# A change to a kernel

A Trainium2 kernel in Tile. Each change is traced through the code before it is run; then its result is given, and at the end why.

## The inputs

From the reference program:

~~~python
D_MODEL = 2048
BATCH = 1
SEQ = 512
DEPTH = 1
CTX_LEN = 256
GRID_W = 64
N_DIR = 2
MIX_WIDTH = D_MODEL
GLA_HEADS = 4
GLA_WIDTH = MIX_WIDTH // 2
GLA_DV = GLA_WIDTH // GLA_HEADS
GLA_DK = GLA_DV // 2
GLA_LR = 16
GLA_NORMALIZER = 16.0
MLSTM_HEADS = 4
MLSTM_WIDTH = MIX_WIDTH - GLA_WIDTH
MLSTM_DV = MLSTM_WIDTH // MLSTM_HEADS
MLSTM_DK = MLSTM_DV // 2
CHUNK = 64
D_FF = 128 * ((8 * D_MODEL // 3 + 127) // 128)
CONV_K = 3
EPS = 1e-6
PROJ_SIZES = (GLA_HEADS * GLA_DK, GLA_HEADS * GLA_DK, GLA_WIDTH, GLA_WIDTH, GLA_LR,
              MLSTM_HEADS * MLSTM_DK, MLSTM_HEADS * MLSTM_DK, MLSTM_WIDTH, MLSTM_WIDTH,
              N_DIR * 2 * MLSTM_HEADS)
PROJ_WIDTH = sum(PROJ_SIZES)
PROJ_SPLITS = tuple(int(s) for s in np.cumsum(PROJ_SIZES)[:-1])
kernel_name = 'hymba_gla_mlstm_convffn_prefix_block'
_drawn_inputs = setup_inputs
def setup_inputs(seed: int = 0) -> dict:
    key = jax.random.key(seed)
    ks = jax.random.split(key, 20)
    f32 = jnp.float32
    L = DEPTH
    def nrm(k, shape, s):
        return jax.random.normal(k, shape, f32) * s
    gate_base = jnp.array([0.0, 3.0], f32)[None, None, :, None]
    return {
        'x': nrm(ks[0], (BATCH, SEQ, D_MODEL), 1.0),
        'c': nrm(ks[1], (BATCH, D_MODEL), 1.0),
        'ctx': nrm(ks[2], (BATCH, CTX_LEN, D_MODEL), 1.0),
        'c_ctx': nrm(ks[3], (D_MODEL,), 1.0),
        'w_mod': nrm(ks[4], (L, D_MODEL, 6 * D_MODEL), D_MODEL ** -0.5),
        'b_mod': nrm(ks[5], (L, 6 * D_MODEL), 0.01),
        'g_norm1': 1.0 + nrm(ks[6], (L, D_MODEL), 0.05),
        'g_norm2': 1.0 + nrm(ks[7], (L, D_MODEL), 0.05),
        'w_in': nrm(ks[8], (L, D_MODEL, PROJ_WIDTH), D_MODEL ** -0.5),
        'gla_w_lr': nrm(ks[9], (L, N_DIR, GLA_LR, GLA_HEADS * GLA_DK), GLA_LR ** -0.5),
        'gla_b_lr': nrm(ks[10], (L, N_DIR, GLA_HEADS * GLA_DK), 0.1),
        'mlstm_b_gate': gate_base + nrm(ks[11], (L, N_DIR, 2, MLSTM_HEADS), 0.1),
        'gla_g_norm': 1.0 + nrm(ks[12], (L, GLA_DV), 0.05),
        'mlstm_g_norm': 1.0 + nrm(ks[13], (L, MLSTM_DV), 0.05),
        'w_out': nrm(ks[14], (L, MIX_WIDTH, D_MODEL), MIX_WIDTH ** -0.5),
        'w_up': nrm(ks[15], (L, D_MODEL, 2 * D_FF), D_MODEL ** -0.5),
        'conv_w': nrm(ks[16], (L, CONV_K, CONV_K, D_FF), 1.0 / CONV_K),
        'conv_b': nrm(ks[17], (L, D_FF), 0.01),
        'w_down': nrm(ks[18], (L, D_FF, D_MODEL), D_FF ** -0.5),
        'g_final': 1.0 + nrm(ks[19], (D_MODEL,), 0.05),
    }
def setup_inputs(seed=0):
    import zlib
    import numpy as np
    out = dict(_drawn_inputs(seed))
    spreads = {}
    factors = {'b_mod': 2.802,
     'gla_b_lr': 2.848,
     'gla_g_norm': 3.113,
     'mlstm_g_norm': 4.485,
     'conv_b': 21.515}
    for name, (base, spread) in spreads.items():
        noise = np.random.default_rng([zlib.crc32(name.encode()), seed]).standard_normal(out[name].shape)
        drawn = base * np.exp(spread * noise) if base else spread * noise
        out[name] = __import__('jax').numpy.asarray(drawn.astype(out[name].dtype))
    for name, factor in factors.items():
        out[name] = (out[name] * factor).astype(out[name].dtype)
    return out
~~~

## The kernel

This version passes the check below. Parts that the changes do not touch are left out, as marked.

~~~python
from contextlib import ExitStack
import numpy as np
import concourse.bacc as bacc
import concourse.bass as bass
import concourse.tile as tile
from concourse import mybir
from concourse._compat import with_exitstack
from concourse.bass_utils import run_bass_kernel_spmd
F32 = mybir.dt.float32
F32R = mybir.dt.float32r
BF16 = mybir.dt.bfloat16
U8 = mybir.dt.uint8
# ... lines 13 to 15 left out
P = 128
HW = 256
D = 2048
KT = D // P
KP = KT // 2
T = 512
TJ = T // P
TC = 256
CJ = TC // P
H = 4
DK = 128
DV = 256
# ... lines 28 to 31 left out
SCALE = DK ** -0.5
DECAY = 1.0 / 16.0
OFF = 192
HEAD = 256
EVEN = (0,)
# ... lines 37 to 42 left out
C_SA = C_SEG + T
C_ID = C_SA + 96
C_ONE = C_ID + P
C_LO = C_ONE + 1
C_END = C_LO + 2
# ... lines 48 to 74 left out
def block_kernel(ctx: ExitStack, tc: tile.TileContext, a: dict, out: bass.AP):
    nc = tc.nc
    V, S, G, PE = nc.vector, nc.scalar, nc.gpsimd, nc.tensor
    def pool(stack, name, bufs=1, space=None, waits="pool"):
        if space is None:
            return stack.enter_context(tc.tile_pool(name=name, bufs=bufs, reuse_waits=waits))
        return stack.enter_context(tc.tile_pool(name=name, bufs=bufs, space=space, reuse_waits=waits))
    def sub(o, x, y):
        V.tensor_tensor(out=o, in0=x, in1=y, op=ALU.subtract)
    def mul(o, x, y):
        return V.tensor_tensor(out=o, in0=x, in1=y, op=ALU.mult).ins
    def add(o, x, y):
        V.tensor_tensor(out=o, in0=x, in1=y, op=ALU.add)
    cast = [None]
    def split(hi, lo, x):
        cast[0] = S.copy(hi, x).ins
        return V.tensor_tensor(out=lo, in0=x, in1=hi.bitcast(F32), op=ALU.subtract).ins
    pinned = [False]
    def mm(*args, **kw):
        ins = PE.matmul(*args, **kw)
        if pinned[0]:
            tc.keep_in_program_order(ins)
    def tr(*args):
        ins = PE.transpose(*args)
        if pinned[0]:
            tc.keep_in_program_order(ins)
    def mm3(o, ah, al, bh, bl, start, stop, **kw):
        mm(o, ah, bh, start=start, stop=False, **kw)
        mm(o, ah, bl, start=False, stop=False, **kw)
        mm(o, al, bh, start=False, stop=stop, **kw)
    keep = pool(ctx, "keep")
    cst = keep.tile([P, C_END + 4], F32, name="cst")
# ... lines 107 to 109 left out
    eps, gate_shift = cst[:, C_END : C_END + 1], cst[:, C_END + 1 : C_END + 4]
    modc = {n: keep.tile([P, KT], F32, name=f"mod{n}") for n in (2, 3, 4, 5)}
    V.memset(eps, EPS)
    yp = pool(ctx, "yp")
    st_a = ExitStack()
    wraw = pool(st_a, "wraw", 4)
    mod_raw = []
    mods_done = set()
    mod_turn = [0]
    crow = [None]
    whi = pool(st_a, "whi", 2)
    wlo = pool(st_a, "wlo", 2)
    actp = pool(st_a, "actp")
    st_p = ExitStack()
    psA = pool(st_p, "psA", 6, PSUM)
# ... lines 125 to 130 stand in the diff
    ones = cst[:, C_ONE : C_ONE + 1].to_broadcast([P, P])
    gn1, gn2, gnf, gnh = cols[:, 0:16], cols[:, 16:32], cols[:, 128:144], cols[:, 144:148]
    bmod = cols[:, 32:128]
    def acc(name, shape=(P, T)):
        return (banks8[0] if banks8 else psA).tile(list(shape), F32, name=name, tag="acc")
    def psb(name, shape=(P, T)):
        return banks8[0].tile(list(shape), F32, name=name, tag="acc") if banks8 else \
            psB.tile(list(shape), F32, name=name, tag="psb")
    def ytile(k, name, shape=(P, T), dtype=F32):
        return yp.tile(list(shape), dtype, name=name, tag=f"y{k}")
    def acttile(k, part, name):
        return actp.tile([P, T], F32R, name=name, tag=f"a{part}{k}")
    last_rsqrt = [None, None]
    def mean_rsqrt(s, n, v, t, o):
        S.activation(t, s, AF.Ln, scale=1.0 / n, bias=eps[0 : s.shape[0], :])
        V.tensor_scalar(out=v, in0=s, scalar1=1.0 / n, scalar2=EPS, op0=ALU.mult, op1=ALU.add)
        last_rsqrt[0] = S.activation(o, t, AF.Exp, scale=-0.5).ins
        V.scalar_tensor_tensor(out=t, in0=o, scalar=-0.5, in1=o, op0=ALU.mult, op1=ALU.mult)
        mul(t, t, v)
        last_rsqrt[1] = V.scalar_tensor_tensor(out=o, in0=t, scalar=1.5, in1=o, op0=ALU.add, op1=ALU.mult).ins
# ... lines 151 to 159 left out
    def load_raw(src, name, n=2, w=512):
        raw = wts[0].tile([P, n, w], F32, name=f"raw_{name}", tag="raw")
        nc.sync.dma_start(raw, src)
        return raw
    def shifted_tile(pl, shape, dtype, by, pad=0, **kw):
        n = int(np.prod(shape[1:]))
        x = pl.tile([shape[0], n + max(by, pad) // 4], dtype, **kw)[:, by // 4 : by // 4 + n]
        return x.rearrange("p (a b) -> p a b", b=shape[2]) if len(shape) == 3 else x
    def split_new(x, name, shape, at=1, by=0):
        pad = HEAD if wts[at] is whi else 0
        hi = shifted_tile(wts[at], [P, *shape], F32R, by, pad, name=f"hi_{name}", tag=f"hi{at}")
        lo = shifted_tile(wts[at + 1], [P, *shape], F32R, by, pad, name=f"lo_{name}", tag=f"lo{at}")
        parted[0] = split(hi, lo, x)
        return hi, lo
    def load_split(src, name, n=2, w=512, queue=(), by=0, at=1):
        raw = load_raw(src, name, n, w)
        with tc.high_priority(), behind(queue):
            parts = split_new(raw, name, (n, w), at, by)
        fill()
        return parts
    def behind(queue):
        stack = ExitStack()
        for ins in queue:
            stack.enter_context(tc.issue_after(ins))
        return stack
    def load_sums(src, name, queue=()):
        x = load_raw(src, name).rearrange("p a (b c) -> p (a b) c", c=HW)
        s = wts[5].tile([P, 4, HW], F32, name=f"sum_{name}", tag="sum")
        with tc.high_priority(), behind(queue):
            plain = split_new(x[:, 0:3, :], f"a{name}", (3, HW), 3)
            add(s[:, 0:2, :], x[:, 0:3:2, :], x[:, 3:4, :].to_broadcast([P, 2, HW]))
            add(s[:, 2, :], s[:, 1, :], x[:, 0, :])
            add(s[:, 3, :], s[:, 2, :], x[:, 1, :])
            sums = split_new(s, f"b{name}", (4, HW))
        return plain, sums
    def unit_steps(src, name, xh, xl, accs, kps=range(KP), queue={}, by=0):
        n = len(accs)
        for kp in kps:
            wh, wl = load_split(src[kp], f"{name}_{kp}", w=P * n, queue=queue.get(kp, ()), by=0 if kp in EVEN else by)
            for i in range(n):
                for kk in range(2):
                    k = 2 * kp + kk
                    mm3(accs[i], wh[:, kk, P * i : P * i + P], wl[:, kk, P * i : P * i + P],
                        xh[k], xl[k], k == 2 * kps[0], k == 2 * kps[-1] + 1)
                yield 1.36
    def unit(src, name, xh, xl, n=4):
        accs = [acc(f"{name}_{i}") for i in range(n)]
        for _ in unit_steps(src, name, xh, xl, accs):
# ... lines 208 to 213 left out
            while debt > 0:
                took = next(steps, None)
                if took is None:
                    debt = 0.0
                    break
                debt -= took
    def mod_load(region, n):
        raws = []
        for q in range(4):
# ... lines 223 to 235 stand in the diff
        return bank, rows
    def mod_cols(region, n, bank, rows):
        pt = bank[:, 256:512].rearrange("p (b c) -> p b c", b=2)
        for b in range(2):
            tr(pt[:, b, :], rows[:, P * b : P * b + P], ident)
        ks = slice(2 * n, 2 * n + 2)
        o = (scol if region == 1 else shcol)[:, ks, :]
        with tc.high_priority():
            V.tensor_reduce(out=o, in_=pt.rearrange("p b (g c) -> p b c g", g=4)[:, :, 0:2, :], axis=mybir.AxisListType.X,
                            op=ALU.add)
            finish_cols(region, n)
    def finish_cols(region, n):
        ks = slice(2 * n, 2 * n + 2)
        o = (scol if region == 1 else shcol)[:, ks, :]
        if region == 1:
            for k in (2 * n, 2 * n + 1):
                V.tensor_scalar(out=scol[:, k, :], in0=scol[:, k, :], scalar1=bp1[:, k : k + 1],
                                scalar2=gn1[:, k : k + 1], op0=ALU.add, op1=ALU.mult)
        else:
            add(o, o, bmod[:, ks].unsqueeze(2).to_broadcast([P, 2, 2]))
    def mod_tile(name):
        if mod_raw:
            return mod_raw[-1].tile([P, 2, T], F32, name=name, tag="raw")
        mod_turn[0] ^= 1
        return wtile(name, ("sc", "qi")[mod_turn[0]], 2, T)
    def mod_chunk(region, k, i):
        name = f"m{region}_{k}_{i}"
        raw = mod_tile(f"raw_{name}")
        nc.sync.dma_start(raw, a["w_mod2"][i, region - 2, k])
        x = raw.rearrange("p a b -> p (a b)")
        at = 2 * (KT * (region - 2) + k) + i
        with tc.issue_after(parted[0]):
            V.scalar_tensor_tensor(out=x, in0=x, scalar=1.0, in1=crow[0], op0=ALU.mult, op1=ALU.mult,
                                   accum_out=mtot[:, at : at + 1])
    def mod_end(region):
        mods_done.add(region)
# ... lines 272 to 280 left out
        crow[0] = accp.tile([P, KP * P], F32, name=f"crow{i}", tag="sums")
        spread(crow[0], i)
    both_rows = [None]
    def last_rows(i):
        both_rows[0] = hcp.tile([P, 2, KP * P], F32, name=f"rows{i}", tag="hc67")
        for n in range(2):
            spread(both_rows[0][:, n, :], 2 * n + i)
    def last_load(i, r):
        raws = []
        for n in range(2):
            raws.append(mraw.tile([P, KP * P], F32, name=f"raw_n{i}{r}{n}", tag="raw"))
            nc.sync.dma_start(raws[n], a["w_mod0"][i, r, n])
        return raws
    def last_sums(i, r, raws, step):
        n, c = step // 2, step % 2
        at = 8 * r + 4 * n + 2 * c + i
        o = raws[n] if c else tmp.tile([P, KP * P], BF16, name=f"none{i}{r}{n}", tag="sq")
        V.scalar_tensor_tensor(out=o, in0=raws[n], scalar=1.0, in1=both_rows[0][:, c, :], op0=ALU.mult,
                               op1=ALU.mult, accum_out=mtot[:, at : at + 1])
    def last_end():
        ks = slice(KT - 2, KT)
        m = mtot[:, 0:16].rearrange("p (r n c i) -> p r n c i", r=2, n=2, c=2)
        for r, o in enumerate((shcol, scol)):
            add(o[:, ks, :], m[:, r, :, :, 0], m[:, r, :, :, 1])
        finish_cols(0, KP - 1)
        finish_cols(1, KP - 1)
    def mod_fillers(regions):
        fillers.append(lambda: mod_row(0))
        for i in range(2):
            for region in regions:
                fillers.extend(lambda r=region, k=k, i=i: mod_chunk(r, k, i) for k in range(KT))
                if i:
                    fillers.append(lambda r=region: mod_end(r))
            if i == 0:
                fillers.extend([lambda: mod_row(1)] + [lambda: None] * 4)
    def project_chunk(kp, wh, wl, o, g, first=0, last=KT - 1):
        ks = list(enumerate((2 * kp, 2 * kp + 1)))
# ... lines 318 to 324 stand in the diff
                for kk, k in ks:
                    mm3(o[:, b, :], hx[0][k][:, js], hx[1][k][:, js], wh[:, kk, 256:], wl[:, kk, 256:],
                        k == first and b == 0, k == last, skip_group_check=True)
# ... lines 328 to 334 stand in the diff
            rate[0] = 1.25 if h > H else 0
            wh, wl = load_split(a["w_heads"][h, kp], f"h{h}_{kp}", by=OFF)
            for g in range(6):
                project_chunk(kp, wh, wl, banks[g], g)
                yield (1.36, 1.36, 1.44, 1.44, 1.04, 1.04)[g]
    def early_group(kp, g, w, sums):
        ps = psb(f"a1_{kp}_{g}", BANKS[g])
        project_chunk(kp, *w, ps, g, 2 * kp, 2 * kp + 1)
        o = old = sums[g]
        if g < 4 and kp in (0, EARLY):
            pl, tag = (actp, f"ah{KT - 4 + g}") if kp == 0 else (yp, f"y{4 + g}")
            o = sums[g] = pl.tile(list(BANKS[g]), F32, name=f"e{kp}_{g}", tag=tag)
        scale = SCALE if g == 0 else 1.0
        with tc.high_priority():
            if kp == 0:
                S.activation(o, ps, AF.Copy, scale=scale)
            else:
                return V.scalar_tensor_tensor(out=o, in0=ps, scalar=scale, in1=old, op0=ALU.mult, op1=ALU.add).ins
    def early_pair(w, sums):
        (wh, wl), ps = w, [psb(f"a1_0_{g}", BANKS[g]) for g in range(2)]
        for n, (ws, xs) in enumerate(((wh, hx[0]), (wl, hx[0]), (wh, hx[1]))):
            for k in range(2):
                for g in range(2):
                    mm(ps[g], ws[:, k, P * g : P * g + P], xs[k], start=(n == 0 and k == 0), stop=(n == 2 and k == 1))
        for g in range(2):
            sums[g] = actp.tile(list(BANKS[g]), F32, name=f"e0_{g}", tag=f"ah{KT - 4 + g}")
            with tc.high_priority():
                S.activation(sums[g], ps[g], AF.Copy, scale=SCALE if g == 0 else 1.0)
    early_both = []
    def silu_rows():
        cr = [tmp.tile([2 * KT, P], F32, name=f"cr{i}", tag="rows") for i in range(2)]
        nc.sync.dma_start(cr[0], a["c_row"])
        S.activation(cr[1], cr[0], AF.Exp, scale=-1.0)
        V.tensor_scalar(out=cr[1], in0=cr[1], scalar1=1.0, scalar2=None, op0=ALU.add)
# ... lines 369 to 420 stand in the diff
            what = turns.get((kp, half))
            if what and g < 4:
                last_sums(*what, lasts[what], g)
            if what == (1, 0) and g == 4:
                last_end()
# ... lines 426 to 446 stand in the diff
                    ins = modulate(kp + 1, "xc")
# ... lines 448 to 467 stand in the diff
    glr = states.tile([98, T + TC], F32R, name="glr")
    acol = states.tile([P, 2, CJ + TJ, H], F32, name="acol")
    thr = states.tile([P, 2, TJ, H], F32, name="thr")
    gcol = states.tile([P, 2, TJ, H], F32, name="gcol")
    wc = states.tile([P, 2, CJ + 2 * TJ - 2, H], F32, name="wc")
    pick = states.tile([96, 128], F32R, name="pick")
    negg = [states.tile([36, T], F32R, name=f"neg{p}") for p in "hl"]
    bg = states.tile([36, 16], F32, name="bg")[:, 0:2]
# ... lines 476 to 481 stand in the diff
    hc = ([], [])
    late_hc = []
    EARLY = 4
    st_0 = ExitStack()
    xp = pool(st_0, "xp")
    tmp = pool(st_0, "tmp0", 2)
    mraw = pool(st_0, "mraw", 7)
    cact = xp.tile([P, KT, 32], F32, name="cact")
    cv = xp.tile([P, 32], F32, name="cv")
    ce = xp.tile([P, 32], F32, name="ce")
    bp1 = xp.tile([P, KT], F32, name="bp1")
# ... lines 493 to 506 stand in the diff
    V.reciprocal(out=ce, in_=ce)
    V.memset(cact, 0.0)
    mul(cact[:, :, 0], cv[:, 0:16], ce[:, 0:16])
    mul(cact[:, :, 1], cv[:, 16:32], ce[:, 16:32])
    V.tensor_scalar(out=bp1, in0=bmod[:, 16:32], scalar1=1.0, scalar2=None, op0=ALU.add)
    def stream_rstd(xs, o, name, n):
        tot = xp.tile([P, T], F32, name=f"sq_{name}", tag="sqs")
        for k, x in enumerate(xs):
            if k == 0:
                sq = tot
            elif len(xs) == KT:
                tag = f"ah{1 + k}" if k < 11 else f"al{k - 9}"
                sq = actp.tile([P, T], F32, name=f"sq_{name}{k}", tag=tag)
            else:
                sq = tmp.tile([P, T], F32, name=f"sq_{name}{k}", tag="sq")
            S.activation(sq, x, AF.Square)
            if k:
                add(tot, tot, sq)
        ps = psb(f"ss_{name}", (P, n))
        for i in range(0, T, n):
            mm(ps, ones, tot[:, i : i + n], start=(i == 0), stop=(i + n == T))
        var = tmp.tile([P, n], F32, name=f"var_{name}", tag="sq")
# ... lines 529 to 534 stand in the diff
            return V.scalar_tensor_tensor(out=lo, in0=x, scalar=shcol[:, k, c : c + 1], in1=hi.bitcast(F32), op0=ALU.add,
                                          op1=ALU.subtract).ins
        ks = (2 * n, 2 * n + 1)
        for k in ks:
            if "x" in streams:
                V.scalar_tensor_tensor(out=xl[k], in0=xl[k], scalar=scol[:, k, 0:1], in1=rl, op0=ALU.mult, op1=ALU.mult)
            if "c" in streams:
# ... lines 542 to 559 stand in the diff
        for k in (2 * n, 2 * n + 1):
            if not 4 <= k < 8:
                S.activation(xl[k], xl[k], AF.Identity, bias=shcol[:, k, 0:1])
    pinned[0] = True
    first, early_sums = project_first()
    pinned[0] = False
    wsm = xp.tile([P, KT, 32], F32, name="wsm", tag="sqs")
    nc.sync.dma_start(wsm, a["w_small"])
    early_w = early_both[0][0:98, :, DK + DV :]
    nc.sync.dma_start(early_w, a["w_lr"][0])
    nc.sync.dma_start(bg, a["b_gate"])
    mskf = mraw.tile([P, len(LEVELS), P], F32, name="mskf", tag="raw")
    nc.sync.dma_start(mskf, a["masks"])
    V.tensor_copy(msk, mskf)
    with tc.issue_after(parted[0]):
        V.tensor_copy(glr[96:98, :], cst[96:98, C_ONE : C_ONE + 1].to_broadcast([2, T + TC]))
    pickf = mraw.tile([96, 128], F32, name="pickf", tag="raw")
    nc.sync.dma_start(pickf, a["picks"])
    V.tensor_copy(pick, pickf)
    gm = [ytile(i, f"gm{i}", (P, n)) for i, n in enumerate((T, TC))]
    def small_rows(i):
        c0, n = ((0, T), (T, TC))[i]
        ps = psb(f"glr{c0}", (96, n))
        mm(ps, cc(C_SA, 96), gm[i], start=True, stop=True)
        o = glr[0:96, c0 : c0 + n]
        with tc.high_priority():
            S.copy(o, ps)
            V.scalar_tensor_tensor(out=o, in0=o.bitcast(F32), scalar=cc(C_LO, 1, 96), in1=ps, op0=ALU.mult, op1=ALU.add)
    def split_rows(wlr, raw):
        S.copy(wlr, raw)
        V.scalar_tensor_tensor(out=wlr, in0=wlr.bitcast(F32), scalar=cc(C_LO + 1, 1, 98), in1=raw,
                               op0=ALU.mult, op1=ALU.add)
    early_wlr = ytile(14, "wlr0", (P, 2, DK), F32R)[0:98]
    pinned[0] = True
    for c0, n, hs, m in ((0, T, hx, gm[0]), (T, TC, hc, gm[1])):
        ps = psb(f"gm{c0}", (P, n))
# ... lines 596 to 639 left out
        S.activation(t, t, AF.Exp, scale=-1.0)
        S.activation(t, t, AF.Ln, bias=1.0)
        V.scalar_tensor_tensor(out=o, in0=ps, scalar=0.0, in1=t, op0=ALU.min, op1=ALU.subtract)
# ... lines 643 to 658 left out
    def gla_prep(h, out):
        wlr = early_wlr
        if h:
            raw = wtile(f"wlraw{h}", "wlraw", 2, DK)[0:98]
# ... lines 663 to 666 left out
        t = wtile(f"lt{h}", "tmp", 2, T)
# ... lines 668 to 674 left out
        def scans():
# ... lines 676 to 682 left out
            for d in range(2):
                at = P * d + (P - 1) * (1 - d)
# ... lines 685 to 691 left out
        ps = psb(f"cdec{h}", (P, CJ, 2, DK))
# ... lines 693 to 697 left out
        ps = psb(f"csum{h}", (P, 2, CJ, DK))
# ... lines 699 to 711 left out
    def crossed(ex, b, fwd):
        n = T // (2 * b)
        at, step = (b, T - b) if fwd else (0, T + b)
# ... lines 715 to 730 left out
    def gla(h, pair, qk, v, kn, vn, yT, prep, fill, after, pending, first=iter(())):
# ... lines 732 to 737 left out
        ps = psb(f"sd{h}", (P, TJ))
        for j in range(TJ):
            mm(ps[:, j : j + 1], scd[:, j, :], cst[:, C_ONE : C_ONE + 1], start=True, stop=True)
        V.scalar_tensor_tensor(out=scd, in0=ident.unsqueeze(1).to_broadcast([P, TJ, P]), scalar=2.0,
                               in1=ps.unsqueeze(2).to_broadcast([P, TJ, P]), op0=ALU.mult, op1=ALU.mult)
# ... lines 743 to 745 left out
        for lv, b in enumerate(LEVELS):
# ... lines 747 to 756 left out
            for i in range(TJ):
                js = slice(P * i, P * i + P)
# ... lines 759 to 770 left out
            if lv == 1:
# ... lines 772 to 784 left out
                for d in range(2):
                    for i in range(TJ - 1):
                        S.activation(kt[d][:, i, :], bt[d][:, P * (i + d) : P * (i + d) + P], AF.Exp, scale=-DECAY,
                                     bias=ends[:, 0, d, i : i + 1])
# ... lines 789 to 813 left out
        junk = wtile(f"junk{h}", "kn", DV)
        ob = wtile(f"ob{h}", "tmp", TJ, DV)
        for j in (1, 2, 0, 3):
            po = psb(f"po{h}_{j}", (P, DV))
            js = slice(P * j, P * j + P)
# ... lines 819 to 826 left out
    def ml_gates(end):
        W = T + TC
        rows = [slice(32 * d, 32 * d + H) for d in range(2)]
# ... lines 830 to 897 left out
    def mlstm(h, _, qk, v, kn, vn, yT):
# ... lines 899 to 906 left out
        qs = wtile(f"qs{h}", "tmp", 2, T)
        pd = []
        for d in range(2):
            rows = slice(32 * d, 32 * d + H)
# ... lines 911 to 916 left out
            for i in range(TJ):
                js = slice(P * i, P * i + P)
# ... lines 919 to 927 left out
        ps = psb(f"ktt{h}", (P, TJ, P))
# ... lines 929 to 943 left out
        ps = psb(f"s{h}", (P, TJ, P))
        for i in range(TJ):
            js = slice(P * i, P * i + P)
# ... lines 947 to 958 left out
        junk = wtile(f"junk{h}", "kn", DV)
        ob = wtile(f"ob{h}", "la", TJ, DV)
        for j in range(TJ):
            for d in range(2):
                po = psb(f"po{h}_{j}{d}", (P, DV + 2))
                js = slice(P * j, P * j + P)
# ... lines 965 to 979 left out
        for _ in finish(h, ob, ssq, yT):
# ... lines 981 to 999 left out
        tiles = ([], (q, k), [v[:, b, :] for v in (v0, v1) for b in range(2)],
                 [e[:, 0:DK] for e in c], [e[:, DK:] for e in c])
# ... lines 1002 to 1016 left out
    tiles = evict(0, first)
# ... lines 1018 to 1026 left out
        for _ in steps:
# ... lines 1028 to 1036 left out
    mod_raw.append(pool(st_3, "mraw3", 4, waits="tile"))
# ... lines 1038 to 1054 left out
    def residual(k, ps, gate, sl=slice(0, T)):
# ... lines 1056 to 1059 left out
    def square(k, sums, pl, tag, sl=slice(0, T), apart=True):
        n = sl.stop - sl.start
        first = not sums
# ... lines 1063 to 1069 left out
        for _ in range(n):
            mm(o, ones, x, start=True, stop=True)
    def token_rstd(sums, pl, name, n=T, idle=0):
        nj = n // P
        ps = psb(f"ps_{name}", (P, nj))
# ... lines 1075 to 1090 left out
    bare, pre = (st_r.enter_context(tc.tile_pool(name=n, bufs=1, side="right")) for n in ("bare", "pre"))
    bh, bl, gate_w = [], [], {}
    for k in range(4):
        for part, name in ((bh, "h"), (bl, "l")):
            part.append(bare.tile([P, T], F32R, name=f"b{name}{k}", tag=f"{name}{k}"))
    bare.tile([P, 56], F32, name="bare_end")
    def gate_raw(kp):
        return load_raw(a["w_up3"][0][kp], f"ug0_{kp}", w=384)
    for kp in range(2, 7):
# ... lines 1100 to 1103 left out
    def bare_tile(k):
        sk = modc[4][:, k : k + 1]
        S.activation(bh[k], x2[k], AF.Copy, scale=sk)
        V.scalar_tensor_tensor(out=bl[k], in0=x2[k], scalar=sk, in1=bh[k].bitcast(F32), op0=ALU.mult, op1=ALU.subtract)
    def gate_product(i, kp, kk, xh, xl, start=False, stop=False):
        wh, wl = (w[:, kk, P * i : P * i + P] for w in gate_w[kp])
        mm3(gate_accs[i], wh, wl, xh, xl, start, stop, skip_group_check=True)
# ... lines 1111 to 1129 left out
    for kp in range(2):
        raw = gate_raw(kp)
        with tc.high_priority():
            gate_w[kp] = split_new(raw, f"ug0_{kp}", (2, 384))
        for kk in range(2):
# ... lines 1135 to 1138 left out
            else:
                V.scalar_tensor_tensor(out=shift_w, in0=raw[:, kk, :], scalar=bk, in1=shift_w, op0=ALU.mult, op1=ALU.add)
# ... lines 1141 to 1144 left out
    with tc.high_priority():
# ... lines 1146 to 1148 left out
    ps = psb("ps_shift", (P, 3))
    for i in range(3):
        mm(ps[:, i : i + 1], shift_w[:, P * i : P * i + P], cst[:, C_ONE : C_ONE + 1], start=(i == 0), stop=(i == 2),
           skip_group_check=True)
    S.copy(gate_shift, ps)
    with tc.high_priority():
        r2 = next(root)
        r2s = bare.tile([P, T], F32, name="r2s", tag="h0")
        S.copy(r2s, r2)
    for i in range(3):
        for kk in range(2):
            gate_product(i, 1, kk, bh[2 + kk], bl[2 + kk], stop=kk == 1)
# ... lines 1161 to 1165 left out
    wts[:] = [pool(ctx, n, b, waits="tile")
              for n, b in (("mraw", 4), ("mhi", 2), ("mlo", 2), ("ahi", 2), ("alo", 2), ("msum", 2))]
    even = pool(ctx, "even", waits="tile")
    ahead = {(p, j): even.tile([P, 4, HW], F32R, name=f"bq{p}{j}", tag=f"b{p}q{j}") for p in "hl" for j in EVEN}
    fp = pool(ctx, "fp", waits="tile")
    cwt = fp.tile([P, NF, 9], F32, name="cwt")
    cbt = fp.tile([P, 152], F32, name="cbt")[:, 0:NF]
    pads = fp.tile([P, 4, ROWS + 2, GW + 2], F32, name="pads")
    bp = {"q": pool(ctx, "bq", waits="tile")}
# ... lines 1175 to 1182 stand in the diff
    def kept(bi):
        tc.keep_in_program_order(bi)
    def weigh(k):
        return V.scalar_tensor_tensor(out=x2[k], in0=x2[k], scalar=modc[4][:, k : k + 1], in1=r2, op0=ALU.mult, op1=ALU.mult)
    def upper(k):
        return S.activation(h2[0][k], x2[k], AF.Identity, bias=modc[3][:, k : k + 1])
    def lower(k):
        return V.scalar_tensor_tensor(out=h2[1][k], in0=x2[k], scalar=modc[3][:, k : k + 1], in1=h2[0][k].bitcast(F32),
                                      op0=ALU.add, op1=ALU.subtract)
    def settle(i):
        return V.tensor_tensor(out=gate_accs[i], in0=gate_accs[i], in1=r2s, op=ALU.mult)
    with tc.high_priority():
# ... lines 1195 to 1200 left out
        for k in [*range(8, KT), *range(4)]:
            weigh(k)
            ins = upper(k).ins
            normed[k] = ins, lower(k).ins
    def half(k, i):
        return x2[k][:, HW * i : HW * i + HW]
    def rest(j):
        return half(4 * (j // 2) + 2, j % 2)
    def token_sums(j):
        k0, k1 = 2 * j, 2 * j + 1
        for k in (k0, k1):
            S.activation(x2[k], x2[k], AF.Identity, bias=modc[3][:, k : k + 1])
        sub(half(k0, 0), half(k0, 1), half(k0, 0))
        sub(half(k0, 1), half(k0, 1), half(k1, 1))
        sub(half(k1, 1), half(k1, 1), half(k0, 0))
        split(flat(bt[0][j][:, 0:2, :]), flat(bt[1][j][:, 0:2, :]), x2[k0])
        sub(rest(j), half(k1, 1), half(k1, 0))
        split(bt[0][j][:, 2, :], bt[1][j][:, 2, :], half(k1, 1))
# ... lines 1219 to 1226 left out
        ps = [acc(f"{name}_{n}", (P, 2, HW)) for n in range(7)]
        for kp in range(KP):
# ... lines 1229 to 1238 left out
    def four(ps, name, put, spare=()):
# ... lines 1240 to 1257 left out
    def up_gate(q):
        if q == 0:
# ... lines 1260 to 1266 left out
            with tc.high_priority():
                for i, ps in enumerate(gate_accs):
                    S.activation(pads[:, i, 1 : ROWS + 1, 1 : GW + 1], ps.rearrange("p (r c) -> p r c", c=GW), AF.Identity,
                                 bias=gate_shift[:, i : i + 1])
# ... lines 1271 to 1304 left out
        ps = seven(a["w_up4"][2 * q - 1], f"uv{q}", queue)
# ... lines 1306 to 1319 left out
    def down_block(q, blk, by_f=False):
# ... lines 1321 to 1323 left out
        ws = {}
        for pair in [fs[:odd]] * odd + [fs[p : p + 2] for p in range(odd, len(fs), 2)]:
            wh, wl = load_split(a["w_down"][blk][:, pair[0] : pair[0] + len(pair), :], f"d{pair[0]}_{blk}", n=len(pair),
                                at=1 if len(pair) == 2 else 3)
# ... lines 1328 to 1356 left out
    banks8.append(pool(ctx, "psM", 8, PSUM, waits="tile"))
# ... lines 1358 to 1361 left out
    for _ in unit_steps(a["w_up3"][1], "uv0", *h2, accs, [*range(2, KP), 0, 1], {2: normed[15], 3: normed[3]}, by=OFF):
        pass
    for i, ps in enumerate(accs):
# ... lines 1365 to 1390 left out
    class Late:
        at = {}
        def tile(self, shape, dtype, name, tag):
            n = self.at.setdefault(tag, len(self.at))
            return ytile((n + 8) % 16, name, shape, dtype)
# ... lines 1396 to 1410 left out
    for n, f in enumerate(fs):
        raw = wts[0].tile([P, T], F32, name=f"raw_dl{f}", tag="raw")
        wh, wl = (shifted_tile(bp["t"], (P, T), F32R, 512 - 2 * OFF, name=f"dl{part}{f}", tag=f"b{part}t{n}") for part in "hl")
# ... lines 1414 to 1458 left out
        for at, (n, i) in enumerate(order):
# ... lines 1460 to 1480 left out
        for _ in scaled(1, r3):
# ... lines 1482 to 1515 left out
    for row in range(0, 96, 32):
# ... lines 1517 to 1532 left out
def build(nc, arrays):
    ins = {k: nc.dram_tensor(f"in_{k}", v.shape, mybir.dt.from_np(v.dtype), kind="ExternalInput").ap()
# ... lines 1535 to 1544 left out
~~~

## The check

Each version is built for the chip and then run in the instruction-level simulator with its race detector on. The run must end, and the outputs must be finite and agree with the reference within bounds. A version can fail by a data race, a semaphore race, a deadlock, NaN or inf, wrong values, a read of memory that it has not written, or a refusal by the build. The simulator fills memory that was never written with NaN and refuses most reads of bytes that still belong to an earlier tile. Tile gives a tile its slot at its first write; tiles of one tag take their slots in the order in which the code first writes them, while other ready work may be reordered; a deadlock over slots is found when the kernel is built.

## Change 1, to the kernel above

~~~diff
--- before.py
+++ after.py
@@ -125,6 +125,8 @@
     psB = pool(st_p, "psB", 2, PSUM)
     wts = [wraw, whi, wlo]
     banks8 = []
+    def flat(x):
+        return x.rearrange("p a b -> p (a b)")
     def cc(off, n=P, p=P):
         return cst[0:p, off : off + n]
     ident = cc(C_ID)
@@ -223,13 +225,15 @@
             raws.append((wraw if q == 3 else mraw).tile([P, 4, 256], F32, name=f"raw_m{region}_{n}_{q}", tag="raw"))
             nc.sync.dma_start(raws[q], a["w_mod1"][region, n, q])
         return raws
-    def mod_rows(region, n, raws):
+    def mod_rows(region, n, raws, between=None):
         bank = psb(f"ps_m{region}_{n}")
         ps = bank[:, 0:256]
         for q in range(4):
             for g in range(4):
                 mm(ps[32 * g : 32 * g + 32, :], cact[:, 4 * q + g, :], raws[q][:, g, :],
                    start=(q == 0), stop=(q == 3), skip_group_check=True)
+            if between and q < 3:
+                between()
         rows = tmp.tile([P, 256], F32, name=f"rows_m{region}_{n}", tag="rows")
         with tc.high_priority():
             S.copy(rows, ps)
@@ -318,7 +322,7 @@
         if g < 2:
             c = slice(P * g, P * g + P)
             for kk, k in ks:
-                mm3(o, wh[:, kk, c], wl[:, kk, c], hx[0][k], hx[1][k], k == first, k == last)
+                mm3(o, wh[:, kk, c], wl[:, kk, c], hx[0][k], hx[1][k], k == first, k == last, skip_group_check=True)
         elif g < 4:
             for b in range(2):
                 js = slice(P * (2 * g - 4 + b), P * (2 * g - 3 + b))
@@ -328,7 +332,8 @@
         else:
             js = slice(P * (g - 4), P * (g - 3))
             for kk, k in ks:
-                mm3(o, hc[0][k][:, js], hc[1][k][:, js], wh[:, kk, P:], wl[:, kk, P:], k == first, k == last)
+                mm3(o, hc[0][k][:, js], hc[1][k][:, js], wh[:, kk, P:], wl[:, kk, P:], k == first, k == last,
+                    skip_group_check=True)
     BANKS = [(P, T)] * 2 + [(P, 2, DV)] * 2 + [(P, DK + DV)] * 2
     def project_steps(h, banks):
         for kp in range(KP):
@@ -369,52 +374,109 @@
         V.reciprocal(out=cr[1], in_=cr[1])
         mul(cr[1], cr[0], cr[1])
         nc.gpsimd.dma_start(crow_d, cr[1])
+    def idle(n):
+        ps = psb("idle")
+        for _ in range(n):
+            mm(ps, flat(cact[:, 0:4, :]), flat(cact), start=True, stop=True)
+    def bare(n, streams):
+        for k in (2 * n, 2 * n + 1):
+            for x, c, o in ((xl[k], 0, hx), (xc[k], 1, hc)):
+                if "xc"[c] in streams:
+                    token_tiles(k, c)
+                    sk = scol[:, k, c : c + 1]
+                    S.activation(o[0][k], x, AF.Copy, scale=sk)
+                    V.scalar_tensor_tensor(out=o[1][k], in0=x, scalar=sk, in1=o[0][k].bitcast(F32), op0=ALU.mult,
+                                           op1=ALU.subtract)
+    def columns(js):
+        for j in js:
+            junk = tmp.tile([P, P], F32, name=f"diag{j}", tag="rows")
+            V.scalar_tensor_tensor(out=junk, in0=rstd[:, P * j : P * j + P], scalar=1.0, in1=ident, op0=ALU.mult,
+                                   op1=ALU.mult, accum_out=rcol[:, j : j + 1])
+    def scale_first(banks, sums, stream):
+        if stream == "x":
+            for o in (*sums[0:2], *banks[0:2]):
+                mul(o, o, rl)
+        for o in (sums, banks):
+            for j in range(TJ) if stream == "x" else range(TJ, TJ + CJ):
+                part = o[2 + j // 2][:, j % 2, :] if stream == "x" else o[j]
+                S.activation(part, part, AF.Copy, scale=rcol[:, j : j + 1])
+    first_bias = {}
+    def first_shifts(ws):
+        V.tensor_copy(cact[:, 0:2, 0:2], shcol[:, 0:2, :])
+        ps = psb("ps_first", (P, 256))
+        for k in range(2):
+            for g in range(4):
+                mm(ps[32 * g : 32 * g + 32, :], cact[:, k, :], ws[1 - g // 2][:, k, 256 * (g % 2) : 256 * (g % 2) + 256],
+                   start=(k == 0), stop=(k == 1), skip_group_check=True)
+        rows = tmp.tile([P, 256], F32, name="rows_first", tag="rows")
+        with tc.high_priority():
+            S.copy(rows, ps)
+        nc.gpsimd.dma_start(brow_d, rows)
+        for h in (0, 1):
+            o = first_bias[h] = mraw.tile([P, KP * P], F32, name=f"bias{h}", tag="raw")
+            def row(half, c, at, n, dims):
+                base = (32 * (2 * (1 - h) + half) + c) * 256
+                nc.gpsimd.dma_start(o[:, at : at + n], bass.AP(brow_d.tensor, brow_d.offset + base + (P if n == P else 0), dims))
+            row(0, 0, 640, 2, [[1, P], [P, 2]])
+            row(1, 0, 384, 256, [[0, P], [1, 256]])
+            row(0, 1, 0, P, [[0, P], [1, P]])
+            row(1, 1, P, 256, [[0, P], [1, 256]])
+    def shift_first(banks, sums):
+        o = first_bias[1][:, 640:641]
+        V.tensor_scalar(out=o, in0=o, scalar1=SCALE, scalar2=None, op0=ALU.mult)
+        for h, xs in ((0, banks), (1, sums)):
+            b = first_bias[h]
+            for i in range(2):
+                S.activation(xs[i], xs[i], AF.Identity, bias=b[:, 640 + i : 641 + i])
+            for i in range(2):
+                add(xs[2 + i], xs[2 + i], b[:, 384:640].unsqueeze(1).to_broadcast([P, 2, DV]))
+            for i in range(2):
+                add(xs[4 + i], xs[4 + i], b[:, 0:384])
     def project_first():
         banks = [acc(f"a0_{g}", BANKS[g]) for g in range(6)]
         both = accp.tile([P, CJ, T], F32, name="e0_c", tag="sums")
         early_both.append(both)
         sums = [None] * 4 + [both[:, j, 0 : DK + DV] for j in range(CJ)]
-        for k in range(14):
-            mm(banks[5], xl[k][:, 0:P], xl[k][:, 0 : DK + DV], start=True, stop=True)
+        w1 = load_split(a["w_heads"][1, 0], "h1_0", by=OFF)
+        load_tokens(range(2))
+        nc.sync.dma_start(xcp[0], a["ctxT"][0])
+        w0 = load_split(a["w_heads"][0, 0], "h0_0", by=OFF)
+        load_tokens(range(2, KT))
+        raws = {r: mod_load(r, 1) for r in (1, 0)}
+        idle(4)
+        rows = mod_rows(1, 0, first_mod, lambda: idle(1))
+        idle(1)
+        mod_cols(1, 0, *rows)
+        with tc.high_priority():
+            bare(0, "x")
+            bare(0, "c")
+        idle(3)
+        early_pair(w1, sums)
+        for g in range(2, 6):
+            early_group(0, g, w1, sums)
+        for g in range(2):
+            project_chunk(0, *w0, banks[g], g, 0, 1)
+        w1 = load_split(a["w_heads"][1, 1], "h1_1", by=OFF)
+        for j in range(1, KT // 2):
+            nc.sync.dma_start(xcp[j], a["ctxT"][j])
+        w0_raw = load_raw(a["w_heads"][0, 1], "h0_1")
         stream_rstd(xl, rl, "l", T)
-        for r in (1, 0):
-            mod_cols(r, 0, *mod_rows(r, 0, mod_load(r, 0)))
-        w1, w0 = (load_split(a["w_heads"][h, 0], f"h{h}_0", by=OFF) for h in (1, 0))
-        for j in range(KT // 2):
-            nc.sync.dma_start(xcp[j], a["ctxT"][j])
-        raws = {r: mod_load(r, 1) for r in (1, 0)}
-        with tc.high_priority():
-            ins = modulate(0, "x")
-        for _ in range(6):
-            mm(banks[5][:, 0:P], ones, rl[:, 0:P], start=True, stop=True)
-        early_pair(w1, sums)
-        for g in range(2, 4):
-            early_group(0, g, w1, sums)
-        project_chunk(0, *w0, banks[0], 0)
+        for g in range(2, 5):
+            project_chunk(0, *w0, banks[g], g, 0, 1)
         rows = mod_rows(1, 1, raws[1])
-        project_chunk(0, *w0, banks[1], 1)
+        project_chunk(0, *w0, banks[5], 5, 0, 1)
         mod_cols(1, 1, *rows)
-        with tc.high_priority(), tc.issue_after(ins):
-            stream_rstd([x.rearrange("p a b -> p (a b)") for x in xcp], rc, "c", TC)
-            ins = modulate(0, "c")
-        for g in range(2, 4):
-            project_chunk(0, *w0, banks[g], g)
         rows = mod_rows(0, 1, raws[0])
-        early_group(0, 4, w1, sums)
+        idle(1)
         mod_cols(0, 1, *rows)
-        early_group(0, 5, w1, sums)
-        with tc.issue_after(ins):
-            modulate(1, "xc")
-        w1 = load_split(a["w_heads"][1, 1], f"h1_1", by=OFF)
+        with tc.high_priority():
+            modulate(1, "x")
+            columns(range(TJ))
+            scale_first(banks, sums, "x")
         for r in (1, 0):
             raws[r] = mod_load(r, 2)
-        nc.sync.dma_start(cst[:, 0:C_ID], a["consts"][:, 0:C_ID])
-        project_chunk(0, *w0, banks[4], 4)
-        rows = mod_rows(1, 2, raws[1])
-        project_chunk(0, *w0, banks[5], 5)
-        mod_cols(1, 2, *rows)
-        shifted(0)
-        loads = {(1, 1): (0, 1), (2, 0): (0, 0), (3, 0): (1, 1), (3, 1): (1, 0)}
+        idle(3)
+        loads = {(2, 0): (0, 1), (2, 1): (0, 0), (3, 0): (1, 1), (3, 1): (1, 0)}
         turns = {(2, 1): (0, 1), (3, 0): (0, 0), (4, 0): (1, 1), (4, 1): (1, 0)}
         lasts = {}
         def last_step(kp, half, g):
@@ -426,21 +488,42 @@
         for kp in range(1, KP):
             if kp == 1:
                 silu_rows()
-                last_rows(0)
             for g in range(6):
-                if g == 5 and kp + 1 < KP - 1:
+                if g == 5 and 1 < kp < KP - 2:
                     rows = mod_rows(0, kp + 1, raws[0])
+                if kp == 1 and g == 2:
+                    with tc.high_priority():
+                        stream_rstd([x.rearrange("p a b -> p (a b)") for x in xcp], rc, "c", TC)
+                        modulate(1, "c")
+                        columns(range(TJ, TJ + CJ))
+                        scale_first(banks, sums, "c")
+                if kp == 2 and g == 2:
+                    rows = mod_rows(1, 3, raws[1])
                 ins = early_group(kp, g, w1, sums)
                 with tc.issue_after(ins):
                     last_step(kp, 0, g)
+                if kp == 2 and g == 2:
+                    mod_cols(1, 3, *rows)
                 if g == 2:
                     with tc.issue_after(ins):
-                        w0 = load_split(a["w_heads"][0, kp], f"h0_{kp}", by=OFF)
-                    if kp + 2 < KP - 1:
-                        raws[1] = mod_load(1, kp + 2)
+                        if kp == 1:
+                            with tc.high_priority():
+                                w0 = split_new(w0_raw, "h0_1", (2, 512), by=OFF)
+                        else:
+                            w0 = load_split(a["w_heads"][0, kp], f"h0_{kp}", by=OFF)
+                    if kp == 2:
+                        raws[0] = mod_load(0, 3)
                     if (kp, 0) in loads:
                         lasts[loads[kp, 0]] = last_load(*loads[kp, 0])
-            if kp + 1 < KP:
+                    if 1 < kp < KP - 3:
+                        raws[1] = mod_load(1, kp + 2)
+                    if kp == KP - 3:
+                        raws[2] = mod_load(0, 0)
+                        again = mraw.tile([P, 2, TC], F32, name="xc_again", tag="raw")
+                        nc.sync.dma_start(again, a["ctxT"][0])
+                        xc[0:2] = [again[:, i, :] for i in range(2)]
+                        first_w = {h: load_raw(a["w_heads"][h, 0], f"b{h}") for h in (1, 0)}
+            if kp > 1 and kp + 1 < KP:
                 if kp + 1 < KP - 1:
                     mod_cols(0, kp + 1, *rows)
                 with tc.issue_after(ins):
@@ -448,20 +531,45 @@
             if kp == 3:
                 last_rows(1)
             shifted(kp)
+            if kp == KP - 1:
+                with tc.high_priority():
+                    shift_first(banks, sums)
             for g in range(6):
-                if g == 3 and kp + 2 < KP - 1:
+                if g == 3 and 1 < kp < KP - 3:
                     rows = mod_rows(1, kp + 2, raws[1])
+                if kp == 1 and g in (2, 4):
+                    r = 2 - g // 2
+                    rows = mod_rows(r, 2, raws[r])
+                if kp == KP - 3 and g == 1:
+                    rows = mod_rows(0, 0, raws[2])
                 project_chunk(kp, *w0, banks[g], g)
                 with tc.issue_after(ins):
                     last_step(kp, 1, g)
+                if kp == 1 and g in (2, 4):
+                    mod_cols(2 - g // 2, 2, *rows)
                 if g == 2 and kp + 1 < KP:
                     w1 = load_split(a["w_heads"][1, kp + 1], f"h1_{kp + 1}", by=OFF)
-                    if kp + 2 < KP - 1:
+                    if kp == 1:
+                        raws[1] = mod_load(1, 3)
+                        with tc.issue_after(ins):
+                            last_rows(0)
+                        nc.sync.dma_start(cst[:, 0:C_ID], a["consts"][:, 0:C_ID])
+                    elif kp + 2 < KP - 1:
                         raws[0] = mod_load(0, kp + 2)
                     if (kp, 1) in loads:
                         lasts[loads[kp, 1]] = last_load(*loads[kp, 1])
-                if g == 3 and kp + 2 < KP - 1:
+                if g == 3 and 1 < kp < KP - 3:
                     mod_cols(1, kp + 2, *rows)
+                if kp == KP - 3 and g == 2:
+                    mod_cols(0, 0, *rows)
+                    with tc.issue_after(ins):
+                        modulate(0, "xc")
+                    shifted(0)
+                if kp == KP - 3 and g == 5:
+                    first_shifts(first_w)
+            if kp == 1:
+                with tc.high_priority():
+                    ins = modulate(2, "xc")
         return banks, sums
     st_h = ExitStack()
     states = pool(st_h, "states")
@@ -476,6 +584,7 @@
     accp = pool(st_h, "accp")
     dram = ctx.enter_context(tc.tile_pool(name="dram", bufs=1, space=bass.MemoryType.DRAM))
     crow_d = dram.tile([2 * KT, P], F32, name="crow_d", tag="crow")
+    brow_d = dram.tile([P, 256], F32, name="brow_d", tag="brow")
     st_hc = ExitStack()
     hcp = pool(st_hc, "hcp")
     hx = ([], [])
@@ -493,14 +602,17 @@
     scol = xp.tile([P, KT, 2], F32, name="scol")
     shcol = xp.tile([P, KT, 2], F32, name="shcol")
     rstd = xp.tile([P, T + TC], F32, name="rstd")
+    rcol = xp.tile([P, TJ + CJ], F32, name="rcol")
     nc.sync.dma_start(cv, a["cvec"])
     xl = [ytile(k, f"xl{k}") for k in range(KT)]
     xcp = [actp.tile([P, 2, TC], F32, name=f"xc{j}", tag=f"al{KT // 2 + j}") for j in range(KT // 2)]
     xc = [xcp[k // 2][:, k % 2, :] for k in range(KT)]
-    for k in range(KT):
-        nc.sync.dma_start(xl[k], a["xT"][k])
     nc.sync.dma_start(cst[:, C_ID : C_LO + 2], a["consts"][:, C_ID : C_LO + 2])
     nc.sync.dma_start(cols, a["cols"])
+    first_mod = mod_load(1, 0)
+    def load_tokens(ks):
+        for k in ks:
+            nc.sync.dma_start(xl[k], a["xT"][k])
     S.preload_act_table_set("natural_log_exp_and_others")
     S.activation(ce, cv, AF.Exp, scale=-1.0)
     V.tensor_scalar(out=ce, in0=ce, scalar1=1.0, scalar2=None, op0=ALU.add)
@@ -529,6 +641,20 @@
         scr = tmp.tile([P, n], F32, name=f"scr_{name}", tag="sq")
         mean_rsqrt(ps, D, var, scr, o)
     rl, rc = rstd[:, 0:T], rstd[:, T:]
+    def token_tiles(k, c):
+        if len((hx, hc)[c][0]) > k:
+            return
+        if c == 0:
+            hx[0].append(acttile(k, "h", f"hTh{k}"))
+            hx[1].append(acttile(k, "l", f"hTl{k}"))
+        elif k < 12:
+            hc[0].append(hcp.tile([P, TC], F32R, name=f"hch{k}"))
+            hc[1].append(hcp.tile([P, TC], F32R, name=f"hcl{k}"))
+        else:
+            if k == 12:
+                late_hc.append(hcp.tile([P, 8, TC], F32R, name="hc67", tag="hc67"))
+            for i in range(2):
+                hc[i].append(late_hc[0][:, 2 * (k - 12) + i, :])
     def modulate(n, streams):
         def part(x, r, k, c, hi, lo):
             S.activation(hi, x, AF.Identity, bias=shcol[:, k, c : c + 1])
@@ -542,18 +668,10 @@
                 V.scalar_tensor_tensor(out=xc[k], in0=xc[k], scalar=scol[:, k, 1:2], in1=rc, op0=ALU.mult, op1=ALU.mult)
         for k in ks:
             if "x" in streams:
-                hx[0].append(acttile(k, "h", f"hTh{k}"))
-                hx[1].append(acttile(k, "l", f"hTl{k}"))
+                token_tiles(k, 0)
                 ins = part(xl[k], rl, k, 0, hx[0][k], hx[1][k])
             if "c" in streams:
-                if k < 12:
-                    hc[0].append(hcp.tile([P, TC], F32R, name=f"hch{k}"))
-                    hc[1].append(hcp.tile([P, TC], F32R, name=f"hcl{k}"))
-                else:
-                    if k == 12:
-                        late_hc.append(hcp.tile([P, 8, TC], F32R, name="hc67", tag="hc67"))
-                    for i in range(2):
-                        hc[i].append(late_hc[0][:, 2 * (k - 12) + i, :])
+                token_tiles(k, 1)
                 ins = part(xc[k], rc, k, 1, hc[0][k], hc[1][k])
         return ins
     def shifted(n):
@@ -1175,8 +1293,6 @@
     def operand(j, part, what, name, shape, dtype=F32R):
         pl = even if what == "q" and j in EVEN else bp[what]
         return pl.tile(list(shape), dtype, name=name, tag=f"b{part}{what}{j}")
-    def flat(x):
-        return x.rearrange("p a b -> p (a b)")
     bq = [[ahead.get((part, j)) or operand(j, part, "q", f"bq{part}{j}", (P, 4, HW)) for j in range(KP)] for part in "hl"]
     h2 = [[flat(b[k // 2][:, 2 * (k % 2) : 2 * (k % 2) + 2, :]) for k in range(KT)] for b in bq]
     normed = {}
~~~

### Trace

1. Hunks in order.
 - `flat` moves up.
 - `mod_rows` gains `between`.
 - `project_chunk` gains `skip_group_check` for g 0, 1, 4, 5.
 - New helpers: `idle` (tag psb), `bare`, `columns` (tag rows), `scale_first` (PSUM banks and sums), `first_shifts` (cact, brow_d, mraw) and `shift_first`.
 - The `project_first` prologue and loop are reordered. Chunk 0 is multiplied before rstd exists, and tiles 0 and 1 are rebuilt at kp=5.
 - Setup: `brow_d`, `rcol`, `first_mod`, `load_tokens`.
 - `token_tiles` is factored out of `modulate`.

2. Names. `bare` is a function, and `bare, pre = (...)` rebinds it later in the same scope. `project_first()` runs before that line, so the closure finds the function. `flat` now exists before `idle`. `brow_d`, `rcol`, `first_mod` and `token_tiles` all run before the call. `xc[0:2] = ...` is a slice assignment, so no local is made.

3. `idle`: lhsT is `flat(cact[:, 0:4, :])`, [128,128]; rhs is `flat(cact)`, [128,512]; the output is one 2 KiB bank. Cact is filled by memset and two muls during setup. Does psB, with 2 slots, survive `mod_rows(1, 0, first_mod, lambda: idle(1))`? The `ps_m1_0` bank holds one slot through `mod_cols`, while four idle tiles pass through the other. Each idle tile has PE writers only and is freed when they end. The slot comes from a free pool, so the held bank blocks nobody. `early_pair` then needs both slots, and by that point `mod_cols` has read its bank.

4. Chunk 0 arithmetic. `bare` gives hi+lo = x·scol without rstd and without shift, so chunk 0 holds W·(x·s). It must later be multiplied by rstd and have W·shift added. Groups 0 and 1 are [channel, token], and `mul(o, o, rl)` scales along tokens. Groups 2 and 3 are [token, 2, DV]; j=0..3 maps to `o[2 + j // 2][:, j % 2, :]`, matching `js` with block 2g-4+b. Groups 4 and 5 use j=4,5 as `o[j]`. `columns` puts the diagonal of each rstd block into `rcol[:, j]`; rstd is equal on all partitions because it comes from a `ones` product. Six columns, TJ+CJ = 6. The scaling agrees.

5. Does a later matmul add onto a bank scaled by V or S? Later chunks use first=0, so start is true only for k=0. The Trainium skill's PSUM page states that engine writes leave the written bits alone and that a matmul without first_mm adds where the bit is set. Chunk 0 set them: with g=2, the b=0 start clears the bank and b=1 overwrites and sets its own columns. So the scaled data is kept and added to. The earlier stop at k=1 comes with `skip_group_check=True` on every branch. The V multiply has one PSUM input plus `rl` in SBUF, which is legal.

6. Order of scaling. All six banks receive chunk 0 before `modulate(1, "x")`; `sums[0..3]` too. The x scaling precedes `early_group(1, 0)`. The c scaling stands at kp=1, g=2, after sums 4 and 5 and banks 4 and 5 have chunk 0, and before `early_group(1, 4)`. Accesses to one tile are traced in that order, so high priority cannot cross them.

7. Modulation coverage, n by n.
 - n=1: (1,1) and (0,1) in the prologue.
 - n=2: kp=1 second half, g=2 gives r=1 and g=4 gives r=0; `modulate(2)` ends kp=1.
 - n=3: (1,3) is loaded at kp=1 second half and used at kp=2, g=2. (0,3) is loaded at kp=2, g=2 and used at g=5.
 - n=4,5,6: region 1 is loaded at kp=2,3,4 first half and used in the second half at g=3. Region 0 is loaded in the second half and used at g=5 of kp=3,4,5, where `1 < kp < KP - 2` holds.
 - n=7 comes from `last_end` at (4,1).
 - Scale 0 comes from the prologue; shift 0 from kp=5.

 Every shcol and scol column is written before its reader.

8. `last` turns. Loads (2,0),(2,1),(3,0),(3,1) feed turns (2,1),(3,0),(4,0),(4,1) with equal keys. `last_rows(0)` at kp=1 precedes the i=0 turns; `last_rows(1)` sits at kp=3 after turn (3,0). Tag hc67 goes on to the k=12 tile at kp=5, after turn (4,1). This closes.

9. Rebuild of tiles 0 and 1 at kp=5. `xl[0]` and `xl[1]` were not changed by `bare`, so `modulate(0, "xc")` starts from raw x. For the context, does `al8` (xcp[0]) get taken by `hTl8` in `modulate(4)` first? Yes, at kp=3; but `again = mraw.tile([P, 2, TC]...)` is reloaded from `a["ctxT"][0]` and `xc[0:2]` points there. xcp[0]'s last readers are `bare` and the c statistics at kp=1, so the slot frees in time. `token_tiles` returns early because the lists are long enough. `stream_rstd` squares use ah2..ah11 and al2..al6, clear of ah0, ah1, al0, al1 and of ah12..15.

10. wraw, 4 slots. First writes: A(first_mod q3), h1_0, h0_0, B, C, h1_1, h0_1, D, E. C needs a freed slot, that of h1_0 or h0_0 after its split or that of A, freed by `mod_rows(1, 0)`, which needs nothing later in the sync queue. At kp=5: (0,6) q3, (0,0) q3, b1 and b0 fill the pool, with h0_5 freed by its split. The next is h1_6 at second half g=2; (0,6) was freed at g=5 and (0,0) at g=1. No cycle.

11. mraw, 7 slots. At kp=2, g=2: (0,3) 3 + last 2 + (1,4) 3 = 8, so one DMA waits for `mod_rows(0, 3)` at g=5, whose operands are queued earlier. At second half g=2, (0,4) and then the (0,0) last pair wait on the first last pair and on (1,4), both already loaded. At kp=5: 3+3+1 = 7. The bias tiles arrive after `mod_rows(0, 0)`. Tag rows: diag0..3 depend on x loads that stand before `cr0` in the sync queue; diag4 and diag5 wait for cr, which ends with its gpsimd DMA. This also closes.

12. whi and wlo, 2 slots: h1_0, h0_0, h1_1, h0_1. h1_1 waits for `early_group(0, 5)`, h0_1 for the last chunk 0, both earlier in PE order. `split_new(w0_raw, "h0_1", (2, 512), by=OFF)` gives the same tile as `load_split` would.

13. `first_shifts`. Cact columns 0 and 1 take shcol for k=0,1, the other 30 stay zero, and no later `mod_rows` or `idle` needs cact. PSUM row 32g+c, g = 2(1-h)+half, matches `base`. All 128 rows are written by four M=32 products, so `rows` reads nothing blank. `[[1, P], [P, 2]]` gives q and k columns at 640 and 641; v of x lies at 384..639; k of ctx (offset P) at 0..127, v of ctx at 128..383. Exactly those are read.

14. Does the `brow_d` read follow its write? The DMA page warns that one queue does not order two DMAs, so a semaphore is needed. Tile tracks the tile, and the read names `brow_d.tensor` in a hand-built AP. How `spread` reads `crow_d` is left out; the printed lines give no break, and the builder's tracking is not guessed at. Some risk remains here.

15. `shift_first` runs at kp=7 before the last chunk. Sums are complete; banks still accumulate and keep the addition by the rule in step 5. sums[0] carries SCALE, and only the h=1 q bias is multiplied by it. Chunk 0 is the only one missing its shift, so it is added once.

16. Weighing. No certain fault appears: values, slots and first writes all close. The riskiest new access is the in-place scaling of open PSUM banks, closed by start being limited to k=0 with the written bits set; next is the `brow_d` round trip. The forecast is a pass.

Verdict before the run: it passes the check (chance of passing: 77 in 100).

### Result

The version passed the check.

## Why change 1 passed

A near version deadlocked:

~~~text
DeadlockException: Deadlock detected!
Tile crow0_4540 (needed by I-4541, InstDMACopy from kernel.py::283) is waiting for a slot of tag 'sums' of pool 'accp' (bufs=1); all of that tag's slots are held by e0_c_176.
Tile hTl8_1182 (needed by I-1184, InstTensorScalarPtr from kernel.py::658) is waiting for a slot of tag 'al8' of pool 'actp' (bufs=1); all of that tag's slots are held by xc0_144.
Tile raw_m1_6_0_1334 (needed by I-1335, InstDMACopy from kernel.py::226) is waiting for a slot of tag 'raw' of pool 'mraw' (bufs=7); all of that tag's slots are held by raw_m0_5_0_1230, raw_m0_5_1_1232, raw_m0_5_2_1234, raw_n100_1238, raw_n101_1240, raw_n110_1111, raw_n111_1113.
[cut]
~~~

From that version to this one:

~~~diff
--- before.py
+++ after.py
@@ -520,4 +520,7 @@
                     if kp == KP - 3:
                         raws[2] = mod_load(0, 0)
+                        again = mraw.tile([P, 2, TC], F32, name="xc_again", tag="raw")
+                        nc.sync.dma_start(again, a["ctxT"][0])
+                        xc[0:2] = [again[:, i, :] for i in range(2)]
                         first_w = {h: load_raw(a["w_heads"][h, 0], f"b{h}") for h in (1, 0)}
             if kp > 1 and kp + 1 < KP:
~~~

The riskiest place is the late rebuild of context tiles 0 and 1. `xcp[0]` takes tag `al8` of `actp` (bufs=1), and `modulate(4)`, called at kp=3, first writes `hTl8` under that tag. Yet `modulate(0, "xc")` runs only in the second half of kp=5, because it needs the shift from `mod_cols(0, 0, *rows)`. The lines with `again` reload `a["ctxT"][0]` into `mraw` and point `xc[0:2]` there, so the old tile's last readers are `bare(0, "c")` and the context statistics at kp=1. `al8` then comes free before kp=3.

The near version lacks only those three lines, and its message names the pair: `hTl8_1182` waits on `al8`, held by `xc0_144`. There the kp=5 read keeps `xc0`, while the kp=4 projections need `hTl8` and, in the pinned TensorE program, precede the `mod_rows(0, 0)` products whose shift that read needs.

The other waits are likely downstream. `raw_m1_6_0` lacks a slot among seven: three of `raw_m0_5`, and four `raw_n1` tiles whose turns lie at kp=4. `crow0` needs the slot of `e0_c`, which is live past the projection, since `early_w` is a part of it.

The deciding rule comes from the code and the message: a bufs=1 slot passes on only after the old tile's last reader, which must not depend on the new tile.

On a chip. No chip run of this version is shown, and a pass in the simulator leaves that open.

The trace in hindsight. The forecast was right. Step 9 decided it: it asked whether `hTl8` takes `al8` before tile 0 is rebuilt, and closed that with the `again` tile, which is exactly what the near version lacks. The recounts hold: 3+3+1 = 7 `mraw` tiles at kp=5, and squares in `ah2`..`ah11` and `al2`..`al6`. Step 14 rested on the left-out body of `spread` and left the `brow_d` round trip open; the pass settles that for the simulator only. Step 11 did not count the nine `mraw` tiles requested before the first `mod_rows` (three loads of three) or the ten requested around kp=3; the pass shows that neither deadlocks.

To carry over. When a change reads an input tile again at a later step, check whether a tile of the same single-slot tag is first written in between and is needed to reach that late read; if so, the wait for the slot closes a cycle, which a copy of its own for the late read, as here, breaks.
